# A change to a kernel

A Trainium2 kernel in Tile. Each change is traced through the code before it is run; then its result is given, and at the end why.

## The inputs

From the reference program:

~~~python
D_MODEL = 2048
BATCH = 1
SEQ = 256
DEPTH = 1
ATTN_WIDTH = D_MODEL // 2
CONV_WIDTH = D_MODEL - ATTN_WIDTH
HEAD_DIM = 128
N_HEADS = ATTN_WIDTH // HEAD_DIM
IN_COLS = 3 * ATTN_WIDTH + 2 * CONV_WIDTH
BLOCK = 256
TOP_BLOCKS = 3
Q_CHUNK = 16
CONV_K = 31
N_BUCKETS = 32
MAX_DISTANCE = 128
N_GROUPS = 4
EXPERTS_PER_GROUP = 8
N_EXPERTS = N_GROUPS * EXPERTS_PER_GROUP
EXPERT_TOP_K = 2
D_EXPERT = 256
PLE_DIM = 256
ALPHA = (2 * DEPTH) ** 0.25
BETA = (8 * DEPTH) ** -0.25
LN_EPS = 1e-5
kernel_name = "hymba_moba_conformer_hmoe_deepnorm"
_drawn_inputs = setup_inputs
def setup_inputs(seed: int = 0) -> dict:
    key = jax.random.key(seed)
    ks = jax.random.split(key, 24)
    f32 = jnp.float32
    nrm = lambda k, shape, s: jax.random.normal(k, shape, f32) * s
    return {
        "x": nrm(ks[0], (BATCH, SEQ, D_MODEL), 1.0),
        "p": nrm(ks[1], (DEPTH, BATCH, SEQ, PLE_DIM), 1.0),
        "w_in": nrm(ks[2], (DEPTH, D_MODEL, IN_COLS), D_MODEL ** -0.5),
        "conv_w": nrm(ks[3], (DEPTH, CONV_K, CONV_WIDTH), CONV_K ** -0.5),
        "conv_b": nrm(ks[4], (DEPTH, CONV_WIDTH), 0.02),
        "conv_ln_g": 1.0 + nrm(ks[5], (DEPTH, CONV_WIDTH), 0.02),
        "conv_ln_b": nrm(ks[6], (DEPTH, CONV_WIDTH), 0.02),
        "w_out": nrm(ks[7], (DEPTH, ATTN_WIDTH + CONV_WIDTH, D_MODEL), BETA * D_MODEL ** -0.5),
        "rel_bias": nrm(ks[8], (N_BUCKETS, N_HEADS), 0.5),
        "ln1_g": 1.0 + nrm(ks[9], (DEPTH, D_MODEL), 0.02),
        "ln1_b": nrm(ks[10], (DEPTH, D_MODEL), 0.02),
        "router_g_w": nrm(ks[11], (DEPTH, D_MODEL, N_GROUPS), D_MODEL ** -0.5),
        "router_g_b": nrm(ks[12], (DEPTH, N_GROUPS), 0.01),
        "router_e_w": nrm(ks[13], (DEPTH, D_MODEL, N_EXPERTS), D_MODEL ** -0.5),
        "router_e_b": nrm(ks[14], (DEPTH, N_EXPERTS), 0.01),
        "expert_w_gu": nrm(ks[15], (DEPTH, N_EXPERTS, D_MODEL, 2 * D_EXPERT), D_MODEL ** -0.5),
        "expert_w_down": nrm(ks[16], (DEPTH, N_EXPERTS, D_EXPERT, D_MODEL), BETA * D_EXPERT ** -0.5),
        "ln2_g": 1.0 + nrm(ks[17], (DEPTH, D_MODEL), 0.02),
        "ln2_b": nrm(ks[18], (DEPTH, D_MODEL), 0.02),
        "ple_w": nrm(ks[19], (DEPTH, PLE_DIM, D_MODEL), 0.5 * PLE_DIM ** -0.5),
        "ple_gate_w": nrm(ks[20], (DEPTH, D_MODEL, D_MODEL), D_MODEL ** -0.5),
    }
def setup_inputs(seed=0):
    import zlib
    import numpy as np
    out = dict(_drawn_inputs(seed))
    spreads = {}
    factors = {'conv_b': 3.532,
     'conv_ln_g': 6.003,
     'conv_ln_b': 5.896,
     'router_g_b': 6.491,
     'router_e_b': 5.383,
     'ln2_g': 2.909,
     'ln2_b': 2.928}
    for name, (base, spread) in spreads.items():
        noise = np.random.default_rng([zlib.crc32(name.encode()), seed]).standard_normal(out[name].shape)
        drawn = base * np.exp(spread * noise) if base else spread * noise
        out[name] = __import__('jax').numpy.asarray(drawn.astype(out[name].dtype))
    for name, factor in factors.items():
        out[name] = (out[name] * factor).astype(out[name].dtype)
    return out
~~~

## The kernel

This version passes the check below.

~~~python
from contextlib import ExitStack, contextmanager
import numpy as np
import concourse.bass as bass
import concourse.tile as tile
from concourse import mybir
from concourse._compat import with_exitstack
F32 = mybir.dt.float32
F32R = mybir.dt.float32r
I32 = mybir.dt.int32
AF = mybir.ActivationFunctionType
ALU = mybir.AluOpType
AX = mybir.AxisListType
SP = mybir.EngineType.SP
P = 128
T = 256
NT = 2
D = 2048
KT = D // P
NH = 8
CT = 8
CONV_K = 31
NE = 32
EPG = 8
NG = 4
CH = 512
NCH = D // CH
NB = 32
EPS = 1e-5
ALPHA = 2.0 ** 0.25
SCALE = P ** -0.5
RING = 6
STATIC = (0,)
N_DENSE = 3
BLOCKS = (((15, 32), (3, 128)), ((7, 64), (19, 32)), ((4, 128), (9, 64)),
          ((23, 32), (5, 128)), ((11, 64), (6, 128)), ((13, 64), (27, 32)))
SIDE_EVERY = 4
CONV_LATE = 600
CNORM_AT, CNORM_LATE = 4, 400
PLE_LATE = 0
WSB = 3
def _t5_bucket(n):
    n = np.maximum(n, 0)
    me = NB // 2
    nf = np.maximum(n, me).astype(np.float32)
    large = me + (np.log(nf / np.float32(me)) / np.log(128 / me) * (NB - me)).astype(np.int32)
    large = np.minimum(large, NB - 1)
    return np.where(n < me, n, large)
def _constants():
    cols, where = [], {}
    def put(name, a):
        full = np.zeros((P, a.shape[1]), np.float32)
        full[: a.shape[0]] = a
        where[name] = (sum(c.shape[1] for c in cols), a.shape[1])
        cols.append(full)
    p = np.arange(P)
    put("ident", np.eye(P))
    put("ones", np.ones((P, P)))
    put("tri", (p[:, None] < p[None, :]).astype(np.float32))
    put("st64", (p[:, None] % 64 == np.arange(64)[None]).astype(np.float32))
    put("st32", (p[:, None] % 32 == np.arange(32)[None]).astype(np.float32))
    put("iota", np.tile(np.arange(P), (P, 1)))
    put("descg", np.tile(NG - np.arange(NG), (P, 1)))
    put("desce", np.tile(NE - np.arange(NE), (P, 1)))
    e = np.arange(NE)
    st = np.isin(e, STATIC)
    kmul = np.where(st, 0, NE)
    kadd = np.where(st, -1 - e, NE - 1 - e)
    put("kmul", np.tile(kmul, (P, 1)))
    put("kadd", np.tile(kadd, (P, 1)))
    put("kmulc", kmul[:, None])
    put("kaddc", kadd[:, None])
    put("ecol", e[:, None])
    put("anti", np.eye(P)[::-1])
    put("avg", np.full((P, P), 1.0 / (CT * P)))
    i = np.arange(384)
    dist = 255 - i
    oh = np.zeros((NB + 1, 384), np.float32)
    oh[_t5_bucket(dist), i] = (dist >= 0)
    oh[NB] = dist < 0
    put("bucket", oh)
    return np.concatenate(cols, 1).astype(np.float32), where
_CONST, _CW = _constants()
_CE = _CW["anti"][0]
_SMALLS = (("convw", CT * CONV_K), ("convb", CT), ("clng", CT), ("clnb", CT), ("relb", NH),
           ("rw", KT * 36), ("rb", 36), ("g1c", KT), ("b1c", KT), ("pT", 2 * T))
_SW, _o = {}, 0
for _n, _s in _SMALLS:
    _SW[_n] = (_o, _s)
    _o += _s
_SN = _o
_SE = _SW["rw"][0]
_RN = _SW["pT"][0] - _SE
@with_exitstack
def tile_trunk(ctx, tc, xT, x, smalls, consts, win_m, win_v, wout, lnrows,
               gu, dn, plew, wgate, out):
    nc = tc.nc
    PE, ACT, DVE, POOL = nc.tensor, nc.scalar, nc.vector, nc.gpsimd
    @contextmanager
    def later(off):
        p = tc.cur_priority
        tc.cur_priority = p + off
        yield
        tc.cur_priority = p
    base = ctx.enter_context(tc.tile_pool(name="base", bufs=1))
    ringp = ctx.enter_context(tc.tile_pool(name="ring", bufs=RING))
    ps = ctx.enter_context(tc.tile_pool(name="ps", bufs=1, space=bass.MemoryType.PSUM))
    dram = ctx.enter_context(tc.tile_pool(name="dram", bufs=1, space=bass.MemoryType.DRAM))
    wsp = ctx.enter_context(tc.tile_pool(name="ws", bufs=WSB))
    rp = ctx.enter_context(tc.tile_pool(name="rp", bufs=1, side="right"))
    NC1 = _CE
    cst = base.tile([P, NC1], F32, name="cst")
    z = [base.tile([P, D], F32, name=f"z{t}") for t in range(NT)]
    epsc = base.tile([P, 1], F32, name="epsc")
    DVE.memset(epsc, EPS)
    stM, stA, stB = ExitStack(), ExitStack(), ExitStack()
    mp = stM.enter_context(tc.tile_pool(name="mp", bufs=1, side="right"))
    ap = stA.enter_context(tc.tile_pool(name="ap", bufs=1))
    cst2 = ap.tile([P, _CONST.shape[1] - NC1], F32, name="cst2")
    sml = ap.tile([P, _SE], F32, name="sml")
    def C(name):
        o, n = _CW[name]
        return cst[:, o:o + n] if o < NC1 else cst2[:, o - NC1:o - NC1 + n]
    def S_(name):
        o, n = _SW[name]
        return sml[:, o:o + n]
    def pst(shape, name, tag):
        return ps.tile(shape, F32, tag=tag, bufs={"g": 4, "d": 2, "x": 2}[tag], name=name)
    def load(src, name):
        t = ringp.tile([P, D], F32, tag="ring", name=name)
        nc.sync.dma_start(t, src)
        return t
    def split(src, h, l):
        ACT.copy(h, src)
        DVE.tensor_tensor(l, src, h.bitcast(F32), op=ALU.subtract)
    def wsplit(src, name):
        h = wsp.tile([P, CH], F32R, tag="wh", name=f"{name}h")
        l = wsp.tile([P, CH], F32R, tag="wl", name=f"{name}l")
        split(src, h, l)
        return h, l
    def mm3(o, lh, ll, rh, rl, start, stop):
        PE.matmul(o, lh, rh, start=start, stop=False)
        PE.matmul(o, lh, rl, start=False, stop=False)
        PE.matmul(o, ll, rh, start=False, stop=stop)
    def rstd_of(var, r, tmp):
        ACT.activation(r, var, AF.Sqrt, bias=epsc, scale=1.0)
        DVE.reciprocal(r, r)
        DVE.tensor_scalar(tmp, var, EPS, None, op0=ALU.add)
        DVE.tensor_tensor(tmp, tmp, r, op=ALU.mult)
        DVE.tensor_tensor(tmp, tmp, r, op=ALU.mult)
        DVE.tensor_scalar(tmp, tmp, -0.5, 1.5, op0=ALU.mult, op1=ALU.add)
        DVE.tensor_tensor(r, r, tmp, op=ALU.mult)
    xstage = [load(xT[i], f"xT{i}") for i in range(2)]
    xh = [ap.tile([P, 8, T], F32R, name=f"xh{i}") for i in range(2)]
    xl = [ap.tile([P, 8, T], F32R, name=f"xl{i}") for i in range(2)]
    for i in range(2):
        for q in range(4):
            qs = slice(2 * q, 2 * q + 2)
            split(xstage[i].rearrange("p (k t) -> p k t", k=8)[:, qs], xh[i][:, qs], xl[i][:, qs])
    def X(kt):
        return xh[kt // 8][:, kt % 8], xl[kt // 8][:, kt % 8]
    mixh = [mp.tile([P, T], F32R, name=f"mixh{i}") for i in range(KT)]
    mixl = [mp.tile([P, T], F32R, name=f"mixl{i}") for i in range(KT)]
    def projT(m, name):
        w = load(win_m[m], f"w{name}")
        o = pst([P, CH], f"p{name}", "g")[:, :T]
        for hf in range(4):
            wh, wl = wsplit(w[:, hf * CH:(hf + 1) * CH], f"ws{name}{hf}")
            for k in range(4):
                kt = hf * 4 + k
                a, b = X(kt)
                mm3(o, wh[:, k * P:(k + 1) * P], wl[:, k * P:(k + 1) * P], a, b, kt == 0, kt == KT - 1)
        return o
    ypad = CONV_K - 1
    yall = ap.tile([P, CT, T], F32, tag="yall", name="yall")
    cw = S_("convw").rearrange("p (c k) -> p c k", c=CT)
    for c in range(CT):
        pa = projT(24 + c, f"a{c}")
        if c == 0:
            nc.sync.dma_start(sml, smalls[:, :_SE])
            nc.sync.dma_start(cst, consts[:, :NC1])
            nc.sync.dma_start(cst2, consts[:, NC1:])
        pg = projT(32 + c, f"g{c}")
        u = ap.tile([P, ypad + T], F32, tag="u", bufs=CT, name=f"u{c}")
        sg = ap.tile([P, T], F32, tag="sg", bufs=2, name=f"sg{c}")
        POOL.memset(u[:, :ypad], 0.0)
        ACT.activation(sg, pg, AF.Sigmoid)
        DVE.tensor_tensor(u[:, ypad:], pa, sg, op=ALU.mult)
        y = yall[:, c]
        with later(CONV_LATE):
            DVE.tensor_scalar(y, u[:, 0:T], cw[:, c, 0:1], S_("convb")[:, c:c + 1], op0=ALU.mult, op1=ALU.add)
            for k in range(1, CONV_K):
                DVE.scalar_tensor_tensor(y, u[:, k:k + T], cw[:, c, k:k + 1], y, op0=ALU.mult, op1=ALU.add)
    v = [ap.tile([P, NH * P], F32, name=f"v{t}") for t in range(NT)]
    for c in range(2):
        o = [pst([P, CH], f"pv{c}{t}", "g") for t in range(NT)]
        for g in range(4):
            w = load(win_v[c, g], f"wv{c}{g}")
            for k in range(4):
                kt = g * 4 + k
                wh, wl = wsplit(w[:, k * CH:(k + 1) * CH], f"wsv{c}{kt}")
                a, b = X(kt)
                for t in range(NT):
                    ts_ = slice(t * P, (t + 1) * P)
                    mm3(o[t], a[:, ts_], b[:, ts_], wh, wl, kt == 0, kt == KT - 1)
        for t in range(NT):
            ACT.copy(v[t][:, c * CH:(c + 1) * CH], o[t])
    relm = ap.tile([NB + 1, NH], F32, name="relm")
    DVE.memset(relm, -1e30)
    DVE.tensor_copy(relm[:NB], S_("relb")[:NB])
    wps = pst([P, CH], "wps", "x")
    PE.matmul(wps[:NH, :384], relm, C("bucket")[:NB + 1], start=True, stop=True)
    wsb = ap.tile([NH, 384], F32, name="wsb")
    ACT.copy(wsb, wps[:NH, :384])
    wdr = dram.tile([NH, 384], F32, name="wdr")
    nc.gpsimd.dma_start(wdr, wsb)
    hank = ap.tile([P, NH, T], F32, name="hank")
    wap = wdr[:]
    nc.gpsimd.dma_start(
        hank, bass.AP(tensor=wap.tensor, offset=wap.offset, ap=[[1, P], [384, NH], [1, T]]))
    for i in range(4):
        fp = pst([P, 2, T], f"flip{i}", "x")
        PE.matmul(fp, C("anti"), hank[:, 2 * i:2 * i + 2], start=True, stop=True)
        ACT.copy(hank[:, 2 * i:2 * i + 2], fp)
    biasn = hank
    def conv_norm():
        mean = pst([P, CH], "cmean", "x")[:, :T]
        for c in range(CT):
            PE.matmul(mean, C("avg"), yall[:, c], start=c == 0, stop=c == CT - 1)
        for c in range(CT):
            DVE.tensor_tensor(yall[:, c], yall[:, c], mean, op=ALU.subtract)
        cvar = pst([P, CH], "cvar", "x")[:, :T]
        for c in range(CT):
            sq = ap.tile([P, T], F32, tag="sg", bufs=2, name=f"sq{c}")
            ACT.activation(sq, yall[:, c], AF.Square)
            PE.matmul(cvar, C("avg"), sq, start=c == 0, stop=c == CT - 1)
        crs = ap.tile([P, T], F32, name="crs")
        ctmp = ap.tile([P, T], F32, name="ctmp")
        rstd_of(cvar, crs, ctmp)
        for c in range(CT):
            DVE.tensor_tensor(yall[:, c], yall[:, c], crs, op=ALU.mult)
            cs = ap.tile([P, T], F32, tag="sg", bufs=2, name=f"cs{c}")
            ACT.activation(cs, yall[:, c], AF.Silu, bias=S_("clnb")[:, c:c + 1], scale=S_("clng")[:, c:c + 1])
            split(cs, mixh[NH + c], mixl[NH + c])
    for h in range(NH):
        if h == CNORM_AT:
            with later(CNORM_LATE):
                conv_norm()
        pq = projT(h, f"q{h}")
        pk = projT(NH + h, f"k{h}")
        qT = ap.tile([P, T], F32, tag="qT", bufs=2, name=f"qT{h}")
        kT = ap.tile([P, T], F32, tag="kT", bufs=2, name=f"kT{h}")
        ACT.copy(qT, pq)
        ACT.copy(kT, pk)
        s = pst([P, CH], f"s{h}", "x")
        PE.matmul(s[:, 0:P], qT[:, 0:P], kT[:, 0:P], start=True, stop=True)
        PE.matmul(s[:, P:P + T], qT[:, P:T], kT, start=True, stop=True)
        pr = ap.tile([P, 3 * P], F32, tag="pr", bufs=2, name=f"pr{h}")
        DVE.scalar_tensor_tensor(pr[:, 0:P], s[:, 0:P], SCALE, biasn[:, h, P:T], op0=ALU.mult, op1=ALU.add)
        DVE.scalar_tensor_tensor(pr[:, P:], s[:, P:P + T], SCALE, biasn[:, h], op0=ALU.mult, op1=ALU.add)
        nm = ap.tile([P, 2], F32, tag="nm", bufs=2, name=f"nm{h}")
        DVE.tensor_reduce(nm[:, 0:1], pr[:, 0:P], axis=AX.X, op=ALU.max, negate=True)
        DVE.tensor_reduce(nm[:, 1:2], pr[:, P:], axis=AX.X, op=ALU.max, negate=True)
        sm = ap.tile([P, 2], F32, tag="sm", bufs=2, name=f"sm{h}")
        ACT.activation(pr[:, 0:P], pr[:, 0:P], AF.Exp, bias=nm[:, 0:1], accum_out=sm[:, 0:1])
        ACT.activation(pr[:, P:], pr[:, P:], AF.Exp, bias=nm[:, 1:2], accum_out=sm[:, 1:2])
        DVE.reciprocal(sm, sm)
        DVE.tensor_scalar(pr[:, 0:P], pr[:, 0:P], sm[:, 0:1], None, op0=ALU.mult)
        DVE.tensor_scalar(pr[:, P:], pr[:, P:], sm[:, 1:2], None, op0=ALU.mult)
        tp = pst([P, CH], f"tp{h}", "x")
        for i in range(3):
            PE.transpose(tp[:, i * P:(i + 1) * P], pr[:, i * P:(i + 1) * P], C("ident"))
        pt = ap.tile([P, 3 * P], F32, tag="pt", bufs=2, name=f"pt{h}")
        ACT.copy(pt, tp[:, :3 * P])
        av = pst([P, CH], f"av{h}", "d")[:, :T]
        hs = slice(h * P, (h + 1) * P)
        PE.matmul(av, v[0][:, hs], pt[:, 0:T], start=True, stop=False)
        PE.matmul(av[:, P:], v[1][:, hs], pt[:, T:], start=False, stop=True)
        split(av, mixh[h], mixl[h])
    stA.close()
    bp = stB.enter_context(tc.tile_pool(name="bp", bufs=1))
    rw = bp.tile([P, _RN], F32, name="rw")
    nc.sync.dma_start(rw, smalls[:, _SE:_SE + _RN])
    def R_(name):
        o, n = _SW[name]
        return rw[:, o - _SE:o - _SE + n]
    for t in range(NT):
        nc.sync.dma_start(z[t], x[t * P:(t + 1) * P])
    lng = bp.tile([P, D], F32, name="lng")
    lnb = bp.tile([P, D], F32, name="lnb")
    nc.sync.dma_start(lng, lnrows[0:1].to_broadcast([P, D]))
    nc.sync.dma_start(lnb, lnrows[1:2].to_broadcast([P, D]))
    st1 = [bp.tile([P, NCH, 6], F32, name=f"st1{t}") for t in range(NT)]
    rw3 = R_("rw").rearrange("p (k n) -> p k n", k=KT)
    gW = bp.tile([P, KT, 36], F32, name="gW")
    bW = bp.tile([P, KT, 36], F32, name="bW")
    DVE.tensor_tensor(gW, rw3, R_("g1c").unsqueeze(2).to_broadcast([P, KT, 36]), op=ALU.mult)
    DVE.tensor_tensor(bW, rw3, R_("b1c").unsqueeze(2).to_broadcast([P, KT, 36]), op=ALU.mult)
    gbs = bp.tile([P, 2, 36], F32, name="gbs")
    DVE.tensor_reduce(gbs[:, 0], gW.rearrange("p k n -> p n k"), axis=AX.X, op=ALU.add)
    DVE.tensor_reduce(gbs[:, 1], bW.rearrange("p k n -> p n k"), axis=AX.X, op=ALU.add)
    gbp = pst([P, 2, 36], "gbp", "x")
    PE.matmul(gbp[:, 0], C("ones"), gbs[:, 0], start=True, stop=True)
    PE.matmul(gbp[:, 1], C("ones"), gbs[:, 1], start=True, stop=False)
    PE.matmul(gbp[:, 1], C("ones")[0:1], R_("rb")[0:1], start=False, stop=True)
    gb = bp.tile([P, 2, 36], F32, name="gb")
    ACT.copy(gb, gbp)
    def stats(zt, st, c):
        DVE.bn_stats(st[:, c], zt[:, c * CH:(c + 1) * CH])
    lgp = pst([P, CH], "lgp", "g")[:, :T]
    for c in range(NCH):
        o = [pst([P, CH], f"po{c}{t}", "g") for t in range(NT)]
        for gi, g in enumerate((2, 3, 0, 1)):
            w = load(wout[c, g], f"wo{c}{g}")
            for k in range(4):
                kt = g * 4 + k
                wh, wl = wsplit(w[:, k * CH:(k + 1) * CH], f"wso{c}{kt}")
                for t in range(NT):
                    ts_ = slice(t * P, (t + 1) * P)
                    mm3(o[t], mixh[kt][:, ts_], mixl[kt][:, ts_], wh, wl,
                        gi == 0 and k == 0, gi == 3 and k == 3)
        zT = bp.tile([P, 4, T], F32, tag="zT", bufs=2, name=f"zT{c}")
        for t in range(NT):
            cs = slice(c * CH, (c + 1) * CH)
            DVE.scalar_tensor_tensor(z[t][:, cs], z[t][:, cs], ALPHA, o[t], op0=ALU.mult, op1=ALU.add)
            stats(z[t], st1[t], c)
            tp = pst([P, 4, P], f"zp{t}{c}", "x")
            for k in range(4):
                kt = c * 4 + k
                PE.transpose(tp[:, k], z[t][:, kt * P:(kt + 1) * P], C("ident"))
            ACT.copy(zT[:, :, t * P:(t + 1) * P], tp)
        for k in range(4):
            kt = c * 4 + k
            PE.matmul(lgp[:36], gW[:, kt], zT[:, k], start=kt == 0, stop=kt == KT - 1)
    stM.close()
    hp = ctx.enter_context(tc.tile_pool(name="hp", bufs=1, side="right"))
    def norm_stats(st, pool, name):
        mv = pool.tile([P, 2], F32, name=f"mv{name}")
        DVE.bn_aggr(mv, st)
        r = pool.tile([P, 1], F32, name=f"r{name}")
        tmp = pool.tile([P, 1], F32, name=f"rt{name}")
        rstd_of(mv[:, 1:2], r, tmp)
        return mv, r
    def norm_transpose(zt, t, c, mv, r, g, b, Th, Tl, name):
        cs = slice(c * CH, (c + 1) * CH)
        DVE.scalar_tensor_tensor(zt[:, cs], zt[:, cs], mv[:, 0:1], g[:, cs], op0=ALU.subtract, op1=ALU.mult)
        DVE.scalar_tensor_tensor(zt[:, cs], zt[:, cs], r, b[:, cs], op0=ALU.mult, op1=ALU.add)
        tp = pst([P, 4, P], f"tr{name}{t}{c}", "x")
        for k in range(4):
            kt = c * 4 + k
            PE.transpose(tp[:, k], zt[:, kt * P:(kt + 1) * P], C("ident"))
        split(tp, Th[:, c * 4:c * 4 + 4, t * P:(t + 1) * P], Tl[:, c * 4:c * 4 + 4, t * P:(t + 1) * P])
    mvr = [norm_stats(st1[t], bp, f"n1{t}") for t in range(NT)]
    lgT = bp.tile([36, T], F32, name="lgT")
    ACT.copy(lgT, lgp[:36])
    lps = pst([P, NT, 36], "lps", "x")
    for t in range(NT):
        PE.transpose(lps[:, t], lgT[:, t * P:(t + 1) * P], C("ident")[:36, :36])
    lg = bp.tile([P, NT, 36], F32, name="lg")
    nmu = bp.tile([P, NT], F32, name="nmu")
    for t in range(NT):
        mv, r = mvr[t]
        DVE.tensor_scalar(nmu[:, t:t + 1], mv[:, 0:1], -1.0, None, op0=ALU.mult)
        DVE.scalar_tensor_tensor(lg[:, t], gb[:, 0], nmu[:, t:t + 1], lps[:, t], op0=ALU.mult, op1=ALU.add)
        DVE.scalar_tensor_tensor(lg[:, t], lg[:, t], r, gb[:, 1], op0=ALU.mult, op1=ALU.add)
    G_ = lg[:, :, 0:NG]
    E_ = lg[:, :, NG:]
    def rt(name, n, pool=None):
        return (pool or bp).tile([P, NT, n], F32, name=name)
    def bc(a, n):
        return a.to_broadcast([P, NT, n])
    def cb(name, n):
        return C(name).unsqueeze(1).to_broadcast([P, NT, n])
    def first_max(src, desc, n, name):
        m = rt(f"{name}m", 1)
        DVE.tensor_reduce(m, src, axis=AX.X, op=ALU.max)
        q = rt(f"{name}q", n)
        DVE.tensor_tensor(q, src, bc(m, n), op=ALU.is_equal)
        DVE.tensor_tensor(q, q, cb(desc, n), op=ALU.mult)
        mq = rt(f"{name}mq", 1)
        DVE.tensor_reduce(mq, q, axis=AX.X, op=ALU.max)
        oh = rt(f"{name}oh", n)
        DVE.tensor_tensor(oh, q, bc(mq, n), op=ALU.is_equal)
        return m, oh
    gm, goh = first_max(G_, "descg", NG, "g")
    gd = rt("gd", NG)
    DVE.tensor_tensor(gd, G_, bc(gm, NG), op=ALU.subtract)
    ACT.activation(gd, gd, AF.Exp)
    pg_ = rt("pg_", 1)
    DVE.tensor_reduce(pg_, gd, axis=AX.X, op=ALU.add)
    gmask = rt("gmask", NG)
    DVE.tensor_scalar(gmask, goh, -1.0, 1e30, op0=ALU.add, op1=ALU.mult)
    el = rt("el", NE)
    for t in range(NT):
        DVE.tensor_tensor(el[:, t].rearrange("p (g e) -> p g e", g=NG),
                          E_[:, t].rearrange("p (g e) -> p g e", g=NG),
                          gmask[:, t].unsqueeze(2).to_broadcast([P, NG, EPG]), op=ALU.add)
    m1, oh1 = first_max(el, "desce", NE, "e")
    el2 = rt("el2", NE)
    DVE.tensor_scalar(el2, oh1, -2e30, None, op0=ALU.mult)
    DVE.tensor_tensor(el2, el2, el, op=ALU.add)
    m2, oh2 = first_max(el2, "desce", NE, "f")
    rr = rt("rr", 1)
    DVE.tensor_tensor(rr, m2, m1, op=ALU.subtract)
    ACT.activation(rr, rr, AF.Exp)
    den = rt("den", 1)
    DVE.tensor_scalar(den, rr, 1.0, None, op0=ALU.add)
    DVE.tensor_tensor(den, den, pg_, op=ALU.mult)
    c1 = rt("c1", 1)
    DVE.reciprocal(c1, den)
    c2 = rt("c2", 1)
    DVE.tensor_tensor(c2, c1, rr, op=ALU.mult)
    Aas = rt("Aas", NE)
    DVE.tensor_tensor(Aas, oh1, oh2, op=ALU.add)
    comb = rt("comb", NE, rp)
    cmb2 = rt("cmb2", NE)
    DVE.tensor_tensor(comb, oh1, bc(c1, NE), op=ALU.mult)
    DVE.tensor_tensor(cmb2, oh2, bc(c2, NE), op=ALU.mult)
    DVE.tensor_tensor(comb, comb, cmb2, op=ALU.add)
    cnt = pst([P, CH], "cnt", "x")
    PE.matmul(cnt[:, 0:NE], C("ones"), Aas[:, 0], start=True, stop=False)
    PE.matmul(cnt[:, 0:NE], C("ones"), Aas[:, 1], start=False, stop=True)
    PE.matmul(cnt[:NE, 64:65], Aas[:, 0], C("ones")[:, 0:1], start=True, stop=False)
    PE.matmul(cnt[:NE, 64:65], Aas[:, 1], C("ones")[:, 0:1], start=False, stop=True)
    pos = pst([P, NT, NE], "pos", "x")
    PE.matmul(pos[:, 0], C("tri"), Aas[:, 0], start=True, stop=True)
    PE.matmul(pos[:, 1], C("ones"), Aas[:, 0], start=True, stop=False)
    PE.matmul(pos[:, 1], C("tri"), Aas[:, 1], start=False, stop=True)
    krow = bp.tile([NE, NE], F32, name="krow")
    DVE.tensor_tensor(krow, cnt[:NE, 0:NE], C("kmul")[:NE], op=ALU.mult)
    DVE.tensor_tensor(krow, krow, C("kadd")[:NE], op=ALU.add)
    kcol = bp.tile([NE, 1], F32, name="kcol")
    DVE.tensor_scalar(kcol, cnt[:NE, 64:65], C("kmulc")[:NE], C("kaddc")[:NE], op0=ALU.mult, op1=ALU.add)
    kgt = bp.tile([NE, NE], F32, name="kgt")
    DVE.tensor_scalar(kgt, krow, kcol, None, op0=ALU.is_gt)
    rank = bp.tile([NE, 1], F32, name="rank")
    DVE.tensor_reduce(rank, kgt, axis=AX.X, op=ALU.add)
    perm = bp.tile([NE, NE], F32, name="perm")
    DVE.tensor_scalar(perm, C("iota")[:NE, :NE], rank, None, op0=ALU.is_equal)
    ordp = pst([P, CH], "ordp", "x")
    PE.matmul(ordp[0:1, 0:NE], C("ecol")[:NE], perm, start=True, stop=True)
    order = rp.tile([1, NE], I32, name="order")
    DVE.tensor_copy(order, ordp[0:1, 0:NE])
    pm = rt("pm", NE)
    DVE.tensor_scalar(pm, pos, 1.0, None, op0=ALU.add)
    DVE.tensor_tensor(pm, pm, Aas, op=ALU.mult)
    DVE.tensor_scalar(pm, pm, -1.0, None, op0=ALU.add)
    tps = pst([P, CH], "tps", "x")
    for t in range(NT):
        PE.transpose(tps[:NE, t * P:(t + 1) * P], pm[:, t], C("ident"))
        PE.transpose(tps[:NE, T + t * P:T + (t + 1) * P], comb[:, t], C("ident"))
    tsb = bp.tile([NE, 2 * T], F32, name="tsb")
    ACT.copy(tsb, tps[:NE])
    srt = pst([P, 2, NT, NE], "srt", "x")
    for i in range(2):
        for t in range(NT):
            PE.matmul(srt[:, i, t], tsb[:, i * T + t * P:i * T + (t + 1) * P], perm, start=True, stop=True)
    sc = rp.tile([P, 2, NT, NE], F32, name="sc")
    DVE.tensor_copy(sc, srt)
    poss = sc[:, 0]
    combs = sc[:, 1]
    hTh = hp.tile([P, KT, T], F32R, name="hTh")
    hTl = hp.tile([P, KT, T], F32R, name="hTl")
    hh = [hp.tile([P, D], F32R, name=f"hh{t}") for t in range(NT)]
    hl = [hp.tile([P, D], F32R, name=f"hl{t}") for t in range(NT)]
    for c in range(NCH):
        for t in range(NT):
            norm_transpose(z[t], t, c, *mvr[t], lng, lnb, hTh, hTl, "h")
    pT = bp.tile([P, 2, T], F32, name="pT")
    o_ = _SW["pT"][0]
    pdr = dram.tile([NT, P, D], F32, name="pdr")
    with later(PLE_LATE):
        pw = [load(plew[k], f"pw{k}") for k in range(2)]
        nc.sync.dma_start(pT, smalls[:, o_:o_ + 2 * T].rearrange("p (k t) -> p k t", k=2))
        for t in range(NT):
            for c in range(NCH):
                cs = slice(c * CH, (c + 1) * CH)
                pl = pst([P, CH], f"pl{c}{t}", "d")
                for k in range(2):
                    PE.matmul(pl, pT[:, k, t * P:(t + 1) * P], pw[k][:, cs], start=k == 0, stop=k == 1)
                ple = bp.tile([P, CH], F32, tag="ple", bufs=3, name=f"ple{t}{c}")
                ACT.copy(ple, pl)
                nc.gpsimd.dma_start(pdr[t, :, cs], ple)
    def sources(src):
        kind, i = src
        if kind == "static":
            gs = [gu[i, g] for g in range(4)]
            ds_ = [dn[i, k] for k in range(2)]
        else:
            e = nc.values_load(order[0:1, i:i + 1], engines=[SP], min_val=0, max_val=NE - 1,
                               skip_runtime_bounds_check_because="an expert's index from a permutation")
            gs = [gu[bass.ds(e, 1), g].rearrange("o p f -> (o p) f") for g in range(4)]
            ds_ = [dn[bass.ds(e, 1), k].rearrange("o p f -> (o p) f") for k in range(2)]
        return f"{kind[0]}{i}", gs, ds_
    def activate(nat, w, name):
        at = rp.tile([P, T], F32, tag="at", bufs=2, name=f"at{name}")
        ACT.activation(at, nat[:, :T], AF.Silu)
        DVE.scalar_tensor_tensor(at, at, w, nat[:, T:], op0=ALU.mult, op1=ALU.mult)
        return at
    def dense(src, cw_):
        name, gs, ds_ = sources(src)
        F = [pst([P, CH], f"F{name}_{t}", "g") for t in range(NT)]
        for g in range(4):
            gp = load(gs[g], f"gu{name}{g}")
            for k in range(4):
                kt = g * 4 + k
                wh, wl = wsplit(gp[:, k * CH:(k + 1) * CH], f"wsg{name}{kt}")
                for t in range(NT):
                    ts_ = slice(t * P, (t + 1) * P)
                    mm3(F[t], hTh[:, kt, ts_], hTl[:, kt, ts_], wh, wl, kt == 0, kt == KT - 1)
            yield
        ah = rp.tile([P, 2, T], F32R, tag="dah", name=f"dah{name}")
        al = rp.tile([P, 2, T], F32R, tag="dal", name=f"dal{name}")
        for t in range(NT):
            at = activate(F[t], cw_(t), f"{name}{t}")
            tp = pst([P, 2, P], f"dtp{name}{t}", "x")
            for k in range(2):
                PE.transpose(tp[:, k], at[:, k * P:(k + 1) * P], C("ident"))
            split(tp, ah[:, :, t * P:(t + 1) * P], al[:, :, t * P:(t + 1) * P])
        dp = [load(ds_[k], f"dn{name}{k}") for k in range(2)]
        for n in range(NCH):
            cs = slice(n * CH, (n + 1) * CH)
            o = [pst([P, CH], f"do{name}{n}{t}", "d") for t in range(NT)]
            for k in range(2):
                wh, wl = wsplit(dp[k][:, cs], f"wsd{name}{n}{k}")
                for t in range(NT):
                    ts_ = slice(t * P, (t + 1) * P)
                    mm3(o[t], ah[:, k, ts_], al[:, k, ts_], wh, wl, k == 0, k == 1)
            for t in range(NT):
                DVE.tensor_tensor(z[t][:, cs], z[t][:, cs], o[t], op=ALU.add)
            if n == 1:
                yield
        yield
    for e in STATIC:
        for _ in dense(("static", e), lambda t, e=e: comb[:, t, e:e + 1]):
            pass
    for t in range(NT):
        split(z[t], hh[t], hl[t])
        ACT.mul(z[t], z[t], ALPHA)
    stB.close()
    stC = ExitStack()
    cp = stC.enter_context(tc.tile_pool(name="cp", bufs=1))
    def gather(blocks, name):
        S = cp.tile([P, NT, 2, 224], F32R, tag="S", bufs=1, name=f"S{name}")
        info = []
        for b, (r0, M) in enumerate(blocks):
            G = P // M
            W = (2 * G - 1) * M
            io = C("iota")[:, :M].unsqueeze(1).to_broadcast([P, G, M])
            Sw = cp.tile([P, NT, P], F32, tag="Sw", name=f"Sw{name}{b}")
            for t in range(NT):
                DVE.tensor_tensor(
                    S[:, t, b, :P].rearrange("p (g m) -> p g m", g=G), io,
                    poss[:, t, r0:r0 + G].unsqueeze(2).to_broadcast([P, G, M]), op=ALU.is_equal)
                if G > 1:
                    DVE.tensor_copy(S[:, t, b, P:W], S[:, t, b, :W - P].bitcast(F32))
                DVE.tensor_tensor(
                    Sw[:, t].rearrange("p (g m) -> p g m", g=G),
                    S[:, t, b, :P].bitcast(F32).rearrange("p (g m) -> p g m", g=G),
                    combs[:, t, r0:r0 + G].unsqueeze(2).to_broadcast([P, G, M]), op=ALU.mult)
            wp = pst([P, 2], f"wp{name}{b}", "x")
            for t in range(NT):
                PE.matmul(wp[:, 0:1], Sw[:, t], C("ones")[:, 0:1], start=t == 0, stop=t == 1)
            w = cp.tile([P, 1], F32, tag="w", bufs=4, name=f"w{name}{b}")
            ACT.copy(w, wp[:, 0:1])
            tabs = []
            for n in range(G):
                tp = pst([P, CH], f"stp{name}{b}{n}", "x")[:, :T]
                o = ((G - n) % G) * M
                for t in range(NT):
                    PE.transpose(tp[:, t * P:(t + 1) * P], S[:, t, b, o:o + P].bitcast(F32), C("ident"))
                sct = cp.tile([P, T], F32R, tag="sct", bufs=7, name=f"sct{name}{b}{n}")
                ACT.copy(sct, tp)
                tabs.append(sct)
            info.append((r0, M, w, tabs, f"{name}{b}"))
        XT = []
        for q in range(8):
            xp = pst([P, 2, T], f"xp{name}{q}", "x")
            for k in range(2):
                kt = q * 2 + k
                i = 0
                for t in range(NT):
                    for hx in (hh, hl):
                        PE.matmul(xp[:, k].rearrange("p (b s) -> p b s", b=2),
                                  hx[t][:, kt * P:(kt + 1) * P], S[:, t, :, :P],
                                  start=i == 0, stop=i == 3)
                        i += 1
            xs = cp.tile([P, 2, T], F32, tag="XT", bufs=10, name=f"XT{name}{q}")
            if q % 2:
                ACT.copy(xs, xp)
            else:
                DVE.tensor_copy(xs, xp)
            XT.append(xs)
        return info, XT
    def block(info, XT, b, before_down=None, done=None):
        r0, M, w, tabs, name = info
        G = P // M
        st = {128: None, 64: "st64", 32: "st32"}[M]
        srcs = [sources(("rank", r0 + e)) for e in range(G)]
        folds = []
        for e in range(G):
            _, gs, _ = srcs[e]
            s0 = b * P + e * M
            pg = pst([P, CH], f"pg{name}{e}", "g")
            for g in range(4):
                gp = load(gs[g], f"gu{name}{e}{g}")
                for k in range(4):
                    kt = g * 4 + k
                    j = kt % G
                    PE.matmul(pg[j * M:(j + 1) * M], XT[kt // 2][:, kt % 2, s0:s0 + M],
                              gp[:, k * CH:(k + 1) * CH],
                              start=kt < G, stop=kt >= KT - G, tile_position=(0, j * M) if G > 1 else None)
                yield
            if G > 1:
                pgs = cp.tile([P, CH], F32, tag="pgs", bufs=4, name=f"pgs{name}{e}")
                ACT.copy(pgs, pg)
                folds.append(pgs)
        if G > 1:
            nat = pst([P, CH], f"nat{name}", "g")
            for e in range(G):
                PE.matmul(nat[e * M:(e + 1) * M], C(st), folds[e], start=True, stop=True,
                          tile_position=(0, e * M))
        else:
            nat = pg
        at = activate(nat, w, name)
        tp = pst([P, 2, P], f"atp{name}", "x")
        for k in range(2):
            PE.transpose(tp[:, k], at[:, k * P:(k + 1) * P], C("ident"))
        aT = cp.tile([P, 2, P], F32, tag="aT", bufs=2, name=f"aT{name}")
        DVE.tensor_copy(aT, tp)
        if before_down:
            before_down()
        Yh = [cp.tile([P, CH], F32R, tag="Yh", bufs=4, name=f"Yh{name}{n}") for n in range(NCH)]
        Yl = [cp.tile([P, CH], F32R, tag="Yl", bufs=4, name=f"Yl{name}{n}") for n in range(NCH)]
        for e in range(G):
            _, _, ds_ = srcs[e]
            dp = [load(ds_[k], f"dn{name}{e}{k}") for k in range(2)]
            for q in range(4 // G):
                dps = pst([P, CH], f"dp{name}{e}{q}", "d")
                for k in range(2):
                    for n in range(q * G, (q + 1) * G):
                        j = (n + e) % G
                        PE.matmul(dps[j * M:(j + 1) * M], aT[:, k, e * M:(e + 1) * M],
                                  dp[k][:, n * CH:(n + 1) * CH],
                                  start=k == 0, stop=k == 1, tile_position=(0, j * M) if G > 1 else None)
                for n in range(q * G, (q + 1) * G):
                    j = (n + e) % G
                    js = slice(j * M, (j + 1) * M)
                    split(dps[js], Yh[n][js], Yl[n][js])
            yield
            yield
        for n in range(NCH):
            for t in range(NT):
                o = pst([P, CH], f"so{name}{n}{t}", "x")
                ts_ = slice(t * P, (t + 1) * P)
                sct = tabs[n % G]
                PE.matmul(o, sct[:, ts_], Yh[n], start=True, stop=False)
                PE.matmul(o, sct[:, ts_], Yl[n], start=False, stop=True)
                zs = z[t][:, n * CH:(n + 1) * CH]
                DVE.tensor_tensor(zs, zs, o, op=ALU.add)
                if done:
                    done(t, n)
    def main_stream():
        nxt = [gather(BLOCKS[0], "p0")]
        for i in range(len(BLOCKS)):
            info, XT = nxt[0]
            def ahead(i=i):
                if i + 1 < len(BLOCKS):
                    nxt[0] = gather(BLOCKS[i + 1], f"p{i + 1}")
            for b in range(2):
                for _ in block(info[b], XT, b, ahead if b else None,
                               done if b and i == len(BLOCKS) - 1 else None):
                    yield BLOCKS[i][b][1]
    def side_stream():
        for r in range(N_DENSE):
            yield from dense(("rank", r), lambda t, r=r: combs[:, t, r:r + 1])
    st2 = [rp.tile([P, NCH, 6], F32, name=f"st2{t}") for t in range(NT)]
    def done(t, c):
        stats(z[t], st2[t], c)
    side = side_stream()
    n = 0
    for M in main_stream():
        if M == 32:
            n += 1
            if n % SIDE_EVERY == SIDE_EVERY - 1:
                next(side, None)
    assert next(side, None) is None
    stC.close()
    dp_ = ctx.enter_context(tc.tile_pool(name="dp", bufs=1))
    g2 = dp_.tile([P, D], F32, name="g2")
    b2 = dp_.tile([P, D], F32, name="b2")
    nc.sync.dma_start(g2, lnrows[2:3].to_broadcast([P, D]))
    nc.sync.dma_start(b2, lnrows[3:4].to_broadcast([P, D]))
    h2h, h2l = hTh, hTl
    mvr = [norm_stats(st2[t], dp_, f"n2{t}") for t in range(NT)]
    for c in range(NCH):
        for t in range(NT):
            norm_transpose(z[t], t, c, *mvr[t], g2, b2, h2h, h2l, "H")
    ple = [dp_.tile([P, D], F32, name=f"plr{t}") for t in range(NT)]
    for c in range(NCH):
        cs = slice(c * CH, (c + 1) * CH)
        o = [pst([P, CH], f"pe{c}{t}", "g") for t in range(NT)]
        for g in range(4):
            w = load(wgate[c, g], f"wg{c}{g}")
            if c == 0 and g == 3:
                for t in range(NT):
                    nc.sync.dma_start(ple[t], pdr[t])
            for k in range(4):
                kt = g * 4 + k
                wh, wl = wsplit(w[:, k * CH:(k + 1) * CH], f"wse{c}{kt}")
                for t in range(NT):
                    ts_ = slice(t * P, (t + 1) * P)
                    mm3(o[t], h2h[:, kt, ts_], h2l[:, kt, ts_], wh, wl, kt == 0, kt == KT - 1)
        for t in range(NT):
            sg = dp_.tile([P, CH], F32, tag="osg", bufs=4, name=f"osg{c}{t}")
            ACT.activation(sg, o[t], AF.Sigmoid)
            DVE.tensor_tensor(sg, sg, ple[t][:, cs], op=ALU.mult)
            DVE.tensor_tensor(sg, sg, z[t][:, cs], op=ALU.add)
            nc.sync.dma_start(out[t * P:(t + 1) * P, cs], sg)
def _layout(i):
    f = lambda a: np.ascontiguousarray(np.asarray(a))
    a = {k: np.asarray(v) for k, v in i.items()}
    xx = a["x"][0]
    w = a["w_in"][0]
    d = {}
    d["xT"] = f(xx.T.reshape(2, 8, P, T).transpose(0, 2, 1, 3).reshape(2, P, D))
    d["x"] = f(xx)
    sm = np.zeros((P, _SN), np.float32)
    def put(name, v):
        o, n = _SW[name]
        sm[:v.shape[0], o:o + n] = v.reshape(v.shape[0], n)
    put("convw", a["conv_w"][0].T.reshape(CT, P, CONV_K).transpose(1, 0, 2))
    put("convb", a["conv_b"][0].reshape(CT, P).T)
    put("clng", a["conv_ln_g"][0].reshape(CT, P).T)
    put("clnb", a["conv_ln_b"][0].reshape(CT, P).T)
    rw = np.concatenate([a["router_g_w"][0], a["router_e_w"][0]], 1)
    put("rw", rw.reshape(KT, P, 36).transpose(1, 0, 2))
    put("rb", np.concatenate([a["router_g_b"][0], a["router_e_b"][0]])[None])
    put("g1c", a["ln1_g"][0].reshape(KT, P).T)
    put("b1c", a["ln1_b"][0].reshape(KT, P).T)
    put("relb", a["rel_bias"])
    put("pT", a["p"][0, 0].T.reshape(2, P, T).transpose(1, 0, 2))
    d["smalls"] = sm
    d["consts"] = _CONST
    d["win_m"] = f(w.reshape(KT, P, 40, P).transpose(2, 1, 0, 3).reshape(40, P, D))
    def chunks(m, nc_):
        return f(m.reshape(4, 4, P, nc_, CH).transpose(3, 0, 2, 1, 4).reshape(nc_, 4, P, D))
    d["win_v"] = chunks(w[:, 2048:3072], 2)
    d["wout"] = chunks(a["w_out"][0], NCH)
    d["lnrows"] = f(np.stack([a["ln1_g"][0], a["ln1_b"][0], a["ln2_g"][0], a["ln2_b"][0]]))
    d["gu"] = f(a["expert_w_gu"][0].reshape(NE, 4, 4, P, CH).transpose(0, 1, 3, 2, 4).reshape(NE, 4, P, D))
    d["dn"] = f(a["expert_w_down"][0].reshape(NE, 2, P, D))
    d["plew"] = f(a["ple_w"][0].reshape(2, P, D))
    d["wgate"] = chunks(a["ple_gate_w"][0], NCH)
    return d
def kernel(**inputs):
    import concourse.bacc as _bacc
    import concourse.tile as _tile
    from concourse.bass_utils import run_bass_kernel_spmd as _run
    nc = _bacc.Bacc("TRN2", target_bir_lowering=False, num_devices=1)
    arrays, args = {}, []
    for name, a in _layout(inputs).items():
        arrays[f"in_{name}_dram"] = a
        args.append(nc.dram_tensor(f"in_{name}_dram", a.shape, mybir.dt.from_np(a.dtype), kind="ExternalInput").ap())
    o = nc.dram_tensor("out_0_dram", (T, D), F32, kind="ExternalOutput").ap()
    with _tile.TileContext(nc) as tc:
        tile_trunk(tc, *args, o)
    r = _run(nc, [arrays], core_ids=[0])
    return r.results[0]["out_0_dram"].reshape(1, T, D)
~~~

## The check

Each version is built for the chip and then run in the instruction-level simulator with its race detector on. The run must end, and the outputs must be finite and agree with the reference within bounds. A version can fail by a data race, a semaphore race, a deadlock, NaN or inf, wrong values, a read of memory that it has not written, or a refusal by the build. The simulator fills memory that was never written with NaN and refuses most reads of bytes that still belong to an earlier tile. Tile gives a tile its slot at its first write; tiles of one tag take their slots in the order in which the code first writes them, while other ready work may be reordered; a deadlock over slots is found when the kernel is built. The race detector takes semaphore waits and drains, with what follows from them, as order. Queue order serves between TensorE's matmuls and transposes, except in the row-tile case below; on another engine it does not order a compute instruction's write after an earlier compute instruction's read, whatever the distance. It also counts as data races, when nothing orders them, two engines on one PSUM bank and 32-partition quadrant, reads included; two matmuls from different row tiles of one tiling mode into one bank and quadrant; and two Pool instructions in which different Q7 cores both read or both write the same 16 partitions, the cores being counted from each operand's start partition. A wait on an engine's compute instruction covers its earlier compute instructions. Most reads of SBUF or PSUM bytes last written under another tensor's name are refused, padding included.

## Change 1, to the kernel above

~~~diff
--- before.py
+++ after.py
@@ -31,9 +31,8 @@
 RING = 6
 STATIC = (0,)
 N_DENSE = 3
-BLOCKS = (((15, 32), (3, 128)), ((7, 64), (19, 32)), ((4, 128), (9, 64)),
-          ((23, 32), (5, 128)), ((11, 64), (6, 128)), ((13, 64), (27, 32)))
-SIDE_EVERY = 4
+PAIRS = (((15, 32), (3, 128), 0), ((7, 64), (8 + 1, 64), None), ((19, 32), (4, 128), 1),
+         ((11, 64), (13, 64), None), ((23, 32), (5, 128), 2), ((27, 32), (6, 128), None))
 CONV_LATE = 600
 CNORM_AT, CNORM_LATE = 4, 400
 PLE_LATE = 0
@@ -350,9 +349,20 @@
             PE.transpose(tp[:, k], zt[:, kt * P:(kt + 1) * P], C("ident"))
         split(tp, Th[:, c * 4:c * 4 + 4, t * P:(t + 1) * P], Tl[:, c * 4:c * 4 + 4, t * P:(t + 1) * P])
     mvr = [norm_stats(st1[t], bp, f"n1{t}") for t in range(NT)]
+    hTh = hp.tile([P, KT, T], F32R, name="hTh")
+    hTl = hp.tile([P, KT, T], F32R, name="hTl")
+    hh = [hp.tile([P, D], F32R, name=f"hh{t}") for t in range(NT)]
+    hl = [hp.tile([P, D], F32R, name=f"hl{t}") for t in range(NT)]
+    def first_norm(c):
+        for t in range(NT):
+            norm_transpose(z[t], t, c, *mvr[t], lng, lnb, hTh, hTl, "h")
+    def behind(ins):
+        return tc.issue_after(ins.ins)
+    first_norm(0)
+    first_norm(1)
     lgT = bp.tile([36, T], F32, name="lgT")
     ACT.copy(lgT, lgp[:36])
-    lps = pst([P, NT, 36], "lps", "x")
+    lps = pst([P, NT, 36], "lps", "d")
     for t in range(NT):
         PE.transpose(lps[:, t], lgT[:, t * P:(t + 1) * P], C("ident")[:36, :36])
     lg = bp.tile([P, NT, 36], F32, name="lg")
@@ -410,18 +420,18 @@
     c2 = rt("c2", 1)
     DVE.tensor_tensor(c2, c1, rr, op=ALU.mult)
     Aas = rt("Aas", NE)
-    DVE.tensor_tensor(Aas, oh1, oh2, op=ALU.add)
+    aas = DVE.tensor_tensor(Aas, oh1, oh2, op=ALU.add)
     comb = rt("comb", NE, rp)
     cmb2 = rt("cmb2", NE)
     DVE.tensor_tensor(comb, oh1, bc(c1, NE), op=ALU.mult)
     DVE.tensor_tensor(cmb2, oh2, bc(c2, NE), op=ALU.mult)
     DVE.tensor_tensor(comb, comb, cmb2, op=ALU.add)
-    cnt = pst([P, CH], "cnt", "x")
+    cnt = pst([P, CH], "cnt", "d")
     PE.matmul(cnt[:, 0:NE], C("ones"), Aas[:, 0], start=True, stop=False)
     PE.matmul(cnt[:, 0:NE], C("ones"), Aas[:, 1], start=False, stop=True)
     PE.matmul(cnt[:NE, 64:65], Aas[:, 0], C("ones")[:, 0:1], start=True, stop=False)
     PE.matmul(cnt[:NE, 64:65], Aas[:, 1], C("ones")[:, 0:1], start=False, stop=True)
-    pos = pst([P, NT, NE], "pos", "x")
+    pos = pst([P, NT, NE], "pos", "d")
     PE.matmul(pos[:, 0], C("tri"), Aas[:, 0], start=True, stop=True)
     PE.matmul(pos[:, 1], C("ones"), Aas[:, 0], start=True, stop=False)
     PE.matmul(pos[:, 1], C("tri"), Aas[:, 1], start=False, stop=True)
@@ -436,21 +446,21 @@
     DVE.tensor_reduce(rank, kgt, axis=AX.X, op=ALU.add)
     perm = bp.tile([NE, NE], F32, name="perm")
     DVE.tensor_scalar(perm, C("iota")[:NE, :NE], rank, None, op0=ALU.is_equal)
-    ordp = pst([P, CH], "ordp", "x")
+    ordp = pst([P, CH], "ordp", "d")
     PE.matmul(ordp[0:1, 0:NE], C("ecol")[:NE], perm, start=True, stop=True)
     order = rp.tile([1, NE], I32, name="order")
-    DVE.tensor_copy(order, ordp[0:1, 0:NE])
+    odi = DVE.tensor_copy(order, ordp[0:1, 0:NE])
     pm = rt("pm", NE)
     DVE.tensor_scalar(pm, pos, 1.0, None, op0=ALU.add)
     DVE.tensor_tensor(pm, pm, Aas, op=ALU.mult)
     DVE.tensor_scalar(pm, pm, -1.0, None, op0=ALU.add)
-    tps = pst([P, CH], "tps", "x")
+    tps = pst([P, CH], "tps", "d")
     for t in range(NT):
         PE.transpose(tps[:NE, t * P:(t + 1) * P], pm[:, t], C("ident"))
         PE.transpose(tps[:NE, T + t * P:T + (t + 1) * P], comb[:, t], C("ident"))
     tsb = bp.tile([NE, 2 * T], F32, name="tsb")
     ACT.copy(tsb, tps[:NE])
-    srt = pst([P, 2, NT, NE], "srt", "x")
+    srt = pst([P, 2, NT, NE], "srt", "d")
     for i in range(2):
         for t in range(NT):
             PE.matmul(srt[:, i, t], tsb[:, i * T + t * P:i * T + (t + 1) * P], perm, start=True, stop=True)
@@ -458,13 +468,10 @@
     DVE.tensor_copy(sc, srt)
     poss = sc[:, 0]
     combs = sc[:, 1]
-    hTh = hp.tile([P, KT, T], F32R, name="hTh")
-    hTl = hp.tile([P, KT, T], F32R, name="hTl")
-    hh = [hp.tile([P, D], F32R, name=f"hh{t}") for t in range(NT)]
-    hl = [hp.tile([P, D], F32R, name=f"hl{t}") for t in range(NT)]
-    for c in range(NCH):
-        for t in range(NT):
-            norm_transpose(z[t], t, c, *mvr[t], lng, lnb, hTh, hTl, "h")
+    with behind(aas):
+        first_norm(2)
+    with behind(odi):
+        first_norm(3)
     pT = bp.tile([P, 2, T], F32, name="pT")
     o_ = _SW["pT"][0]
     pdr = dram.tile([NT, P, D], F32, name="pdr")
@@ -474,7 +481,7 @@
         for t in range(NT):
             for c in range(NCH):
                 cs = slice(c * CH, (c + 1) * CH)
-                pl = pst([P, CH], f"pl{c}{t}", "d")
+                pl = pst([P, CH], f"pl{c}{t}", "g")
                 for k in range(2):
                     PE.matmul(pl, pT[:, k, t * P:(t + 1) * P], pw[k][:, cs], start=k == 0, stop=k == 1)
                 ple = bp.tile([P, CH], F32, tag="ple", bufs=3, name=f"ple{t}{c}")
@@ -530,12 +537,18 @@
             if n == 1:
                 yield
         yield
-    for e in STATIC:
-        for _ in dense(("static", e), lambda t, e=e: comb[:, t, e:e + 1]):
+    st_gen = [dense(("static", e), lambda t, e=e: comb[:, t, e:e + 1]) for e in STATIC]
+    for g in st_gen:
+        for _ in range(4):
+            next(g)
+    for c in range(NCH):
+        cs = slice(c * CH, (c + 1) * CH)
+        for t in range(NT):
+            split(z[t][:, cs], hh[t][:, cs], hl[t][:, cs])
+            ACT.mul(z[t][:, cs], z[t][:, cs], ALPHA)
+    for g in st_gen:
+        for _ in g:
             pass
-    for t in range(NT):
-        split(z[t], hh[t], hl[t])
-        ACT.mul(z[t], z[t], ALPHA)
     stB.close()
     stC = ExitStack()
     cp = stC.enter_context(tc.tile_pool(name="cp", bufs=1))
@@ -659,31 +672,38 @@
                 DVE.tensor_tensor(zs, zs, o, op=ALU.add)
                 if done:
                     done(t, n)
-    def main_stream():
-        nxt = [gather(BLOCKS[0], "p0")]
-        for i in range(len(BLOCKS)):
-            info, XT = nxt[0]
-            def ahead(i=i):
-                if i + 1 < len(BLOCKS):
-                    nxt[0] = gather(BLOCKS[i + 1], f"p{i + 1}")
-            for b in range(2):
-                for _ in block(info[b], XT, b, ahead if b else None,
-                               done if b and i == len(BLOCKS) - 1 else None):
-                    yield BLOCKS[i][b][1]
-    def side_stream():
-        for r in range(N_DENSE):
-            yield from dense(("rank", r), lambda t, r=r: combs[:, t, r:r + 1])
     st2 = [rp.tile([P, NCH, 6], F32, name=f"st2{t}") for t in range(NT)]
     def done(t, c):
         stats(z[t], st2[t], c)
-    side = side_stream()
-    n = 0
-    for M in main_stream():
-        if M == 32:
-            n += 1
-            if n % SIDE_EVERY == SIDE_EVERY - 1:
-                next(side, None)
-    assert next(side, None) is None
+    def dense_rank(r):
+        return dense(("rank", r), lambda t: combs[:, t, r:r + 1])
+    nxt = [gather(PAIRS[0][:2], "p0")]
+    for i, (b0, b1, side) in enumerate(PAIRS):
+        info, XT = nxt[0]
+        def ahead():
+            if i + 1 < len(PAIRS):
+                nxt[0] = gather(PAIRS[i + 1][:2], f"p{i + 1}")
+        last = done if i == len(PAIRS) - 1 else None
+        s0 = block(info[0], XT, 0, ahead if b0[1] == 32 else None, last if b0[1] == 32 else None)
+        s1 = block(info[1], XT, 1, None if b0[1] == 32 else ahead, None if b0[1] == 32 else last)
+        sd = dense_rank(side) if side is not None else iter(())
+        if b0[1] == 32:
+            for n in range(16):
+                next(s0)
+                for _ in range((n + 1) * 6 // 16 - n * 6 // 16):
+                    next(s1)
+            for _ in s1:
+                pass
+            for n, _ in enumerate(s0):
+                if n % 4 != 3:
+                    next(sd, None)
+        else:
+            for _ in s0:
+                pass
+            for _ in s1:
+                pass
+        for _ in sd:
+            pass
     stC.close()
     dp_ = ctx.enter_context(tc.tile_pool(name="dp", bufs=1))
     g2 = dp_.tile([P, D], F32, name="g2")
~~~

### Trace

1. The diff, hunk by hunk.
 - Constants: `BLOCKS` and `SIDE_EVERY` go, and `PAIRS` holds six pairs, each with a side rank or `None`.
 - Norm hunk: `hTh`, `hTl`, `hh`, `hl` are created earlier in `hp`. `first_norm(0)` and `first_norm(1)` run before the router, and `lps` moves to tag "d".
 - Router hunks: `cnt`, `pos`, `ordp`, `tps`, `srt` move from "x" to "d". `aas` and `odi` are kept as handles.
 - `first_norm(2)` and `first_norm(3)` run under `issue_after`.
 - `pl` moves from "d" to "g".
 - Static dense: four `next` calls, then a per-chunk split and ALPHA scaling, then the rest.
 - Main loop: `s0` and `s1` are interleaved. `ahead` goes to `s0` when its M is 32, otherwise to `s1`. The tags touched include g, d, x, ring, pgs, Yh, Yl, S, sct, XT, w and aT.

2. Early norm. Does `norm_transpose` destroy anything that the router reads? It rewrites `z[t]`. The router reads `lgp`, which was filled from `zT`, and `mvr`, which was made from `st1`. Both come before `first_norm(0)` in the code, and the statistics are read out of `z` before that. Tile tracks the write after the read. The question closes with `mvr = [norm_stats(st1[t], ...)]`.

3. Tag "d" for the router. `cnt` and `pos` are both live, which makes two slots. `ordp` needs one. `cnt` is released by `krow` and `kcol`, neither of which needs `ordp`. `pos` is released by the first `pm`, which needs only `pos`. `tps` and `srt` follow, each drained by a copy. `pst` looks up bufs for "d" as 2, so the cycle is free.

4. `behind(aas)` adds NoSync edges to `aas` from the DVE instructions that its block traces. All of them come later in the code, so no backward edge arises. `odi` is likewise a DVE instruction. Whether the returned object has an `ins` field is not in the printed lines.

5. `pl` in "g". `lgp` was released by the `lgT` copy. Each `pl` is drained into `ple` (bufs 3) and from there goes to DRAM. Nothing in that chain waits on a later g tile.

6. Static expert. `dense` yields after each of four g trips, so four `next` calls issue all the gate matmuls into `F`. `hh` and `hl` are then split from the normed `z`, which is scaled by ALPHA. The rest adds `o` to the scaled `z`. Before the change the expert was added before both operations; now the value is ALPHA·h plus the expert, and `hh` holds plain h. The new form is the usual residual arithmetic and does not look worse. The reference's own line is not printed.

7. Yield counts. For M = 32, G = 4, the gate phase gives 4·4 = 16 yields and the down phase 4·2 = 8. For M = 128, G = 1, they are 4 and 2. The loop gives `s1` an increment of (n+1)·6//16 − n·6//16. That is 0 at n = 0, 0 at n = 1, 1 at n = 2 and 1 at n = 15, so 6 in all. No `StopIteration` escapes. `for _ in s1` then issues its scatter. `s0` has 8 yields left; n = 0,1,2,4,5,6 advance `sd`, whose six yields match, and `for _ in sd` finishes it.

8. PSUM tag "g" while interleaved: `s1`'s `pg` stays live next to `s0`'s `pg`, which is drained into `pgs` (bufs 4, four folds). That fits in four slots. Yh and Yl (bufs 4): `s1` takes four, and its scatter comes before `s0`'s Yh in the code. XT has bufs 10. The gate reads of both blocks precede `ahead`, so the current eight are released before the next gather needs them all. The single `S` slot is last read by the earlier gather. These close.

9. `sct` has bufs 7 and is unchanged. Which tables are live at `ahead`? In `block`, `before_down()` runs before the scatter that reads `tabs[n % G]`.
 - Before the change, block 0 finished first. Pair 0 had 1 live + 2 + 4 = 7.
 - Pair 1 had 4 + 1 + 2 = 7, so 7 was an exact fit.
 - Now for pair 0, `s0` is (15,32) with 4 tables unread, and its `ahead` gathers (7,64),(9,64), which is 2 + 2. That makes 8.
 - Pair 1: `s1`'s 2 + 5 = 7.
 - Pair 2: 4 + 4 = 8.
 - Pair 3: 2 + 5 = 7.
 - Pair 4: `s0` is (23,32) with 4, and the gather of (27,32),(6,128) needs 4 + 1. That makes 9.

10. Does 8 of 7 block? In pair 0 the last `stp` holds one "x" slot while its `ACT.copy(sct, tp)` has no `sct` slot. The other "x" slot still serves `xp0` to `xp7` in turn, since their copies go to XT. `s0`'s down phase uses "d", and its `so` tiles use the free "x" slot. The scatter releases `s0`'s tables and the copy proceeds. Ready ACT work may be reordered past the blocked copy, so pairs 0 and 2 can survive.

11. Now 9 of 7, in pair 4. Seven slots less `s0`'s four leave three. The tables of `p5` block 0, n = 0, 1, 2, take them.
 - `stp` n = 3 is transposed into "x" slot A, and its copy waits for an `sct` slot.
 - `wp` for block 1 takes slot B, is copied to `w` and leaves.
 - The `stp` of block 1, n = 0, takes slot B, and its copy also waits for `sct`.
 - Both "x" slots (`"x": 2`) are now held. The next "x" tiles are `xp0` and on, then the side expert's two `dtp` tiles, and after them the `so` tiles of `s0`'s scatter.

12. Can any `sct` slot free otherwise? `s0`'s four tables are read only by `PE.matmul(o, sct[:, ts_], Yh[n], ...)` and the same with `Yl[n]`, whose output `o` is an "x" tile behind both held ones. Tiles of one tag are first written in code order, so `so` cannot overtake `stp` or `xp`. `s1`'s table was already counted as free, and those of `p3` too. The next blocks' `sct` readers come later still. The cycle is: `sct` copy → scatter of (23,32) → "x" slot → `sct` copy. No schedule avoids it.

13. Remaining place: the final pair, i = 5. `ahead` does nothing, and `last` is attached to `s0`, whose scatter is the later one. `PAIRS[5]` has side None, so `st2` sees the final `z`.

14. Weighing. The values look sound, and the moved norm and the static split follow from tracked dependencies. The certain fault is the slot cycle at pair 4, where nine live `sct` tables meet seven slots and both "x" banks fill with undrained transposes. It is met while the schedule is built, before any simulation. The forecast is a deadlock over slots.

Verdict before the run: it deadlocks (chance of passing: 6 in 100).

### Result

The version deadlocked.

~~~text
DeadlockException: Deadlock detected!
Tile sctp503_7512 (needed by I-7513, InstTensorCopy from kernel.py::585) is waiting for a slot of tag 'sct' of pool 'cp' (bufs=7); all of that tag's slots are held by sctp400_7044, sctp401_7049, sctp402_7054, sctp403_7059, sctp500_7497, sctp501_7502, sctp502_7507.
Tile xpp50_7529 (needed by I-7530, InstMatmult from kernel.py::596) is waiting for a slot of tag 'x' of pool 'ps' (bufs=2); all of that tag's slots are held by stpp503_7509, stpp510_7524.
Tile wsdr211h_7919 (needed by I-7921, InstTensorCopy from kernel.py::132) is waiting for a slot of tag 'wh' of pool 'ws' (bufs=3); all of that tag's slots are held by wsdr200h_7885, wsdr201h_7895, wsdr210h_7909.
Tile gup5002_8057 (needed by I-8058, InstDMACopy from kernel.py::129) is waiting for a slot of tag 'ring' of pool 'ring' (bufs=6); all of that tag's slots are held by dnp4030_7931, dnp4031_7933, dnr20_7879, dnr21_7881, gup5000_8045, gup5001_8051.
If the tiles on a line above must be live at the same time, raise bufs= for their tag or give some of them another tag.
  line 785, in kernel: with _tile.TileContext(nc) as tc:
~~~

## Trying a fix

Steps 9, 11 and 12 found it: `sctp503` waits while `sctp400` to `sctp403` and `sctp500` to `sctp502` hold all 7 slots; `stpp503` and `stpp510` hold both "x" banks. Nine tables need nine slots; one `XT` buffer pays for the two added.

~~~diff
--- before.py
+++ after.py
@@ -582,5 +582,5 @@
                 for t in range(NT):
                     PE.transpose(tp[:, t * P:(t + 1) * P], S[:, t, b, o:o + P].bitcast(F32), C("ident"))
-                sct = cp.tile([P, T], F32R, tag="sct", bufs=7, name=f"sct{name}{b}{n}")
+                sct = cp.tile([P, T], F32R, tag="sct", bufs=9, name=f"sct{name}{b}{n}")
                 ACT.copy(sct, tp)
                 tabs.append(sct)
@@ -598,5 +598,5 @@
                                   start=i == 0, stop=i == 3)
                         i += 1
-            xs = cp.tile([P, 2, T], F32, tag="XT", bufs=10, name=f"XT{name}{q}")
+            xs = cp.tile([P, 2, T], F32, tag="XT", bufs=9, name=f"XT{name}{q}")
             if q % 2:
                 ACT.copy(xs, xp)
~~~

The pairs need 8, 7, 8, 7 and 9 tables at `ahead`, so every `sct` copy gets a slot and the "x" banks drain. Two tables add 2048 bytes per partition and one `XT` fewer returns 2048, so the nearly full SBUF total stays. Nine `XT` slots still hold one gather's eight, whose readers all precede the next gather. A race or a wrong value that the build failure hid remains the main risk. Chance of passing: 85 in 100.

The patched version passed the check.

The run confirms that the program builds and passes the simulator's checks; it was not run on a chip. The patch cures the fault for the check, adds no order over `sct`, and gives up one spare `XT` buffer. "Nine tables need nine slots" holds for keeping them all at once; by step 10's argument eight would leave only one copy waiting. No run tested nine `XT` slots alone.

## Why change 1 failed

Tiles of one tag take slots in code order, and a cycle over slots is found at build; the stated check says so. `block` calls `before_down()` ahead of the scatter that reads its own tables, so a block's unread tables and all those of the next `gather` compete for one tag. Before the change the order of blocks protected these lines: that sum never exceeded seven.

On a chip. The build stops while the instructions are being ordered, so no program exists and nothing reaches a chip.

The trace in hindsight. Steps 9, 11 and 12 decided it, and they hold. Step 10, which let pairs 0 and 2 survive at 8 of 7, is borne out so far as the message goes: it shows the build stuck at p5. Step 4 left open whether the handle has an `ins` field; the patched version built with those lines, so that doubt is settled. Step 6 rested on a reference line that is not printed; the patched version keeps the new order of the static expert and its values are within the bounds. No second fault appeared.

To carry over. When a prefetch call moves to another block, add all tiles of the tag that are still unread at the call, of whichever block, to everything the prefetch creates under that tag, for every pair. If the sum exceeds the slots, check whether the tiles' readers need a slot of any tag that the blocked producers hold or stand ahead of.
